# A change to a kernel

A Trainium2 kernel in raw Bass. Each change is traced through the code before it is run; then its result is given, and at the end why.

## The inputs

From the reference program:

~~~python
D_MODEL = 1024
BATCH = 1
SEQ = 512
DEPTH = 1
POOL_WINDOWS = (2, 4, 8, 16)
POOL_GROUPS = len(POOL_WINDOWS)
POOL_GROUP_W = 128
POOL_W = POOL_GROUPS * POOL_GROUP_W
N_HEADS = 8
HEAD_DIM = 64
N_KV_GROUPS = 2
HEADS_PER_GROUP = N_HEADS // N_KV_GROUPS
ATTN_W = N_HEADS * HEAD_DIM
KV_W = N_KV_GROUPS * HEAD_DIM
N_KV_SLOTS = 6
N_NSA_BRANCHES = 3
CMP_BLOCK = 32
CMP_STRIDE = 16
CMP_HIDDEN = 128
SEL_BLOCK = 64
N_SELECT = 16
WINDOW = 512
QUERY_CHUNK = 16
ROPE_THETA = 500000.0
ROT_DIM = HEAD_DIM // 4
N_MERGE = 2
D_FF = 2816
CONV_WIDTH = 3
IN_W = POOL_W + ATTN_W + N_KV_SLOTS * KV_W + N_HEADS * N_NSA_BRANCHES + N_MERGE * D_MODEL
RMS_EPS = 1e-6
NEG_INF = -1e30
SEL_FORCE = 1e9
DEPTH_2 = 2
CHUNK = 64
Q_BLOCK = 128
EPS = 1e-6
GLA_HEADS = 4
GLA_DK = 64
GLA_DV = 128
GLA_RANK = 16
GLA_TAU = 16.0
DSA_HEADS = 4
DSA_HD = 128
IDX_HEADS = 8
IDX_HD = 64
TOPK_MAX = 256
DIFF_HEADS = 4
DIFF_HD = 64
BR_W = 512
N_BRANCH = 3
N_IN = int(sum(SIZES))
F32 = jnp.float32
def setup_inputs(seed=0):
    out = dict(first_inputs(seed))
    for name, value in second_inputs(seed + 1).items():
        if name != "x":
            out[name + "_2"] = value
    return out
def setup_inputs(seed=0):
    import zlib
    import numpy as np
    out = dict(_drawn_inputs(seed))
    spreads = {}
    factors = {'q_norm_g': 8.0,
     'k_norm_g': 8.0,
     'conv_b': 8.0,
     'norm_g_2': 2.858,
     'gla_ba_2': 2.958,
     'gla_norm_g_2': 7.579,
     'dsa_qn_g_2': 8.0,
     'dsa_kn_g_2': 8.0,
     'diff_qn_g_2': 8.0,
     'diff_kn_g_2': 8.0,
     'diff_lq1_2': 3.294,
     'diff_lk1_2': 8.0,
     'diff_lk2_2': 8.0}
    for name, (base, spread) in spreads.items():
        noise = np.random.default_rng([zlib.crc32(name.encode()), seed]).standard_normal(out[name].shape)
        drawn = base * np.exp(spread * noise) if base else spread * noise
        out[name] = jnp.asarray(drawn.astype(out[name].dtype))
    for name, factor in factors.items():
        out[name] = (out[name] * factor).astype(out[name].dtype)
    return out
~~~

## The kernel

This version passes the check below. Parts that the changes do not touch are left out, as marked.

~~~python
from contextlib import ExitStack
import numpy as np
import concourse.bass as bass
from concourse import mybir
F32 = mybir.dt.float32
F32R = mybir.dt.float32r
BF16 = mybir.dt.bfloat16
I32 = mybir.dt.int32
ALU = mybir.AluOpType
ACT = mybir.ActivationFunctionType
AX = mybir.AxisListType
P = 128
S = 512
D = 1024
KT = D // P
QT = S // P
# ... lines 17 to 20 left out
N_CMP = 31
# ... lines 22 to 27 left out
CH = 64
LAYERS = 2
CHUNK = 2048
OFF = (0, 128, 384, 768)
TRI = 1280
KOFF = (0, 512, 896, 1152)
# ... lines 34 to 36 left out
V_QG, V_KG = 124, 125
V_PE = 128
V_GLA, V_DQ, V_DK, V_CQ, V_CK = 192, 194, 196, 198, 200
# ... lines 40 to 42 left out
C_ID, C_ONE, C_SUF = 0, 128, 256
C_INVF, C_IND, C_CNT = 384, 392, 394
C_VALID, C_EPS, C_ONES1, C_S128, C_S64 = 458, 459, 460, 461, 462
C_LINIT, C_1ML = 463, 465
C_E128 = 467
# ... lines 48 to 56 left out
BLOCK1 = [("u", 2, 2), ("cmp", 1, 2), ("q", 2, 4), ("ksw", 1, 4), ("vsw", 1, 4), ("nsag", 1, 1),
          ("mg", 8, 2), ("merge1", 4, 4), ("wout", 4, 2),
# ... lines 59 to 65 stand in the diff
    for name, n, per in sections:
        at[name] = (c, n, t, per)
# ... lines 68 to 74 left out
def section(name, l=None):
    if l is None:
        return POS1[name]
    c, n, t, per = POS2[name]
    return CHUNKS1 + CHUNKS2 * l + c, n, TILES1 + TILES2 * l + t, per
def two_block_kernel(nc, x_in, pos_in, w_in, vec_in, cst_in, msk_in, cmpw_in, small_in, out):
    with ExitStack() as ctx:
        def sb(name, shape, dt):
            return ctx.enter_context(nc.sbuf_tensor(name, shape, dt))
        def sem(name):
            return ctx.enter_context(nc.semaphore(name))
        xT = sb("xT", [P, KT, S], F32)
# ... lines 87 to 95 left out
        pp = [ctx.enter_context(nc.psum_tensor(f"pp{i}", [P, S], F32)) for i in range(2)]
        ps = [ctx.enter_context(nc.psum_tensor(f"ps{i}", [P, S], F32)) for i in range(2)]
        pt = [ctx.enter_context(nc.psum_tensor(f"pt{i}", [P, S], F32)) for i in range(2)]
        po = [ctx.enter_context(nc.psum_tensor(f"po{i}", [P, S], F32)) for i in range(2)]
        def wv(at, *dims):
            n = int(np.prod(dims))
            v = work[:, at:at + n]
            if len(dims) == 2:
                v = v.rearrange("p (a b) -> p a b", a=dims[0])
            elif len(dims) == 3:
                v = v.rearrange("p (a b c) -> p a b c", a=dims[0], b=dims[1])
            return v
        def rv(at, *dims):
            n = int(np.prod(dims))
            v = split[:, at:at + n]
            if len(dims) == 2:
                v = v.rearrange("p (a b) -> p a b", a=dims[0])
            elif len(dims) == 3:
                v = v.rearrange("p (a b c) -> p a b c", a=dims[0], b=dims[1])
            return v
        def col(c, n=1):
            return vec[:, c:c + n]
        def con(c, n=1):
            return cst[:, c:c + n]
        ident, ones, suf = (con(c, P) for c in (C_ID, C_ONE, C_SUF))
# ... lines 121 to 124 left out
        evac = sem("evac")
        const_in = sem("const_in")
        stage = {e: sem(f"stage_{e}") for e in ("pe", "act", "dve", "pool")}
        sq_ready, ss_done, root_ready = sem("sq_ready"), sem("ss_done"), sem("root_ready")
# ... lines 129 to 136 stand in the diff
        kvc_done = sem("kvc_done")
        sc_ready, mx_ready, ex_done = sem("sc_ready"), sem("mx_ready"), sem("ex_done")
# ... lines 139 to 143 left out
        part_hi = sem("part_hi")
# ... lines 145 to 149 left out
        y_ready, y_lo, m_lo = sem("y_ready"), sem("y_lo"), sem("m_lo")
# ... lines 151 to 153 left out
        suf_done, decayed, kdec_ready = sem("suf_done"), sem("decayed"), sem("kdec_ready")
        u_done, state_ready, gla_o = sem("u_done"), sem("state_ready"), sem("gla_o")
# ... lines 156 to 159 left out
        kr_ready, kc_out = sem("kr_ready"), sem("kc_out")
        t_done, t_hi, t_lo = sem("t_done"), sem("t_hi"), sem("t_lo")
# ... lines 162 to 168 stand in the diff
        def stage_end(eng, me):
            eng.drain().then_inc(stage[me], 1)
            stage_no[me] += 1
            for other in stage:
                if other != me:
                    eng.wait_ge(stage[other], stage_no[me])
# ... lines 175 to 186 left out
        def dve_conv(dve, c, slot):
            dve.wait_ge(w_hi, c + 1)
            nc.vector.tensor_tensor(wlo[:, slot, :], wraw[:, slot, :], whi[:, slot, :].bitcast(F32),
                                    ALU.subtract).then_inc(w_lo, 1)
# ... lines 191 to 201 left out
        def pe_fm(pe, name, l, h, kt, cols, ready=None, last_late=False, only=None):
# ... lines 203 to 270 left out
        def par_of(name, l):
            c, _, t, _ = section(name, l)
            return t % 2, c % 2
        def act_tiles(act, name, l, evacuate, only=None):
            c0, n, t0, per = section(name, l)
            par0, slot0 = par_of(name, l)
            def body(j):
                for k in range(min(2, n)):
                    for m in range(per):
                        t = t0 + (2 * j + k) * per + m
                        act.wait_ge(mm_done, t + 1)
                        evacuate(pp[(par0 + k * per + m) % 2], (2 * j + k) * per + m, m).then_inc(evac, 1)
                    act_next(act, name, l, c0 + 2 * j + k, (slot0 + k) % 2)
            if only is not None:
                body(only)
            else:
                pairs(act, max(1, n // 2), body, peel=is_last(name, l))
# ... lines 288 to 292 left out
        def dve_next(dve, name, l, after=None):
            c0, n, t0, per = section(name, l)
            _, slot0 = par_of(name, l)
            def body(j):
                for k in range(min(2, n)):
                    if not is_last(name, l) or c0 + 2 * j + k + 2 < CHUNKS:
                        dve_conv(dve, c0 + 2 * j + k + 2, (slot0 + k) % 2)
                    if after is not None:
                        for m in range(per):
                            after((2 * j + k) * per + m, t0 + (2 * j + k) * per + m)
            pairs(dve, max(1, n // 2), body, peel=is_last(name, l))
# ... lines 304 to 330 left out
        def inverse_root(dve, inv, root, squares, dim):
            nc.vector.reciprocal(inv, root)
            dve.drain()
            nc.vector.scalar_tensor_tensor(out=root, in0=inv, scalar=-0.5 / dim, in1=inv, op0=ALU.mult, op1=ALU.mult)
            dve.drain()
            nc.vector.scalar_tensor_tensor(out=root, in0=squares, scalar=EPS * dim, in1=root, op0=ALU.add, op1=ALU.mult)
            dve.drain()
            nc.vector.scalar_tensor_tensor(out=inv, in0=root, scalar=1.5, in1=inv, op0=ALU.add, op1=ALU.mult)
            dve.drain()
        def dve_norm(dve, n, gain):
# ... lines 341 to 345 left out
            for k in range(KT + 2):
                if k < KT:
                    nc.vector.scalar_tensor_tensor(out=wv(T_T + 512 * k, 512), in0=xT[:, k, :], scalar=gain(k),
                                                   in1=ps[1][:, :], op0=ALU.mult, op1=ALU.mult).then_inc(nrm_ready, 1)
# ... lines 350 to 354 left out
        def pool_norm(pool, n):
            for k in range(0, KT, 2):
                pool.wait_ge(nrm_hi, KT * n + k + 1)
                nc.gpsimd.tensor_tensor(hlo[:, k, :], wv(T_T + 512 * k, 512), hhi[:, k, :].bitcast(F32),
# ... lines 359 to 416 stand in the diff
        vc_f = wv(7296, P)
# ... lines 418 to 446 left out
        qr = [[rv(5120 + 1024 * b + 512 * y, 512) for y in range(2)] for b in range(2)]
        kr = [[rv(7168 + 1024 * b + 512 * y, 512) for y in range(2)] for b in range(2)]
# ... lines 449 to 455 stand in the diff
        sc_f = [None, wv(12800, 256), wv(13056, 384), wv(13440, S)]
# ... lines 457 to 459 left out
        ikr = [rv(4096 + 512 * y, 512) for y in range(2)]
        z_b, cq_tm, ck_tm, z_c = xT[:, 0:4, :], xT[:, 4:8, :], wv(4096, 4, S), wv(6144, 4, S)
# ... lines 462 to 468 stand in the diff
        dec_f, wa2_f = wv(14848, 2, 8), wv(12288, 256)
        ln_ss, ln_root, ln_inv = nst[:, 0:64], nst[:, 104:168], nst[:, 168:232]
# ... lines 471 to 608 left out
        def copy_to(dst, func=ACT.Copy, **kw):
            return lambda bank, n, m: nc.scalar.activation(tile(dst, n), bank[:, :], func, **kw)
        def tile(v, n):
            return v[:, n, :] if isinstance(n, int) else v[:, bass.ds(n, 1), :].rearrange("p a s -> p (a s)")
# ... lines 613 to 620 left out
        def act_branch(act, name, l, post0, branch, also=None):
            c0, n, t0, per = section(name, l)
            par0, slot0 = par_of(name, l)
            for k in range(n):
                for m in range(4):
                    tt = 4 * k + m
                    act.wait_ge(mm_done, t0 + tt + 1)
                    if tt >= 2:
                        act.wait_ge(post, post0 + tt - 1)
                    nc.scalar.activation(branch[:, m % 2, :], pp[(par0 + m) % 2][:, :], ACT.Copy).then_inc(evac, 1)
                    if also is not None:
                        also(tt)
                act_next(act, name, l, c0 + k, (slot0 + k) % 2)
# ... lines 634 to 653 left out
        def y_rows(g):
            return slice(64 * g, 64 * g + 64)
# ... lines 656 to 662 left out
        def pe_tm_tile(pe, name, l, n):
            c0, _, t0, _ = section(name, l)
            par0, slot0 = par_of(name, l)
            k, i = n // QT, n % QT
            if i == 0:
                pe.wait_ge(w_lo, c0 + k + 1)
            pe.wait_ge(evac, t0 + n - 1)
            wh, wl = weights((slot0 + k) % 2, KT, 256)
            tt = slice(i * P, i * P + P)
            for x in range(KT):
                last = three(pp[(par0 + n) % 2][:, 0:256], (hhi[:, x, tt], hlo[:, x, tt]), (wh[:, x, :], wl[:, x, :]),
                             x == 0, x == KT - 1)
            last.then_inc(mm_done, 1)
        def act_tm_tile(act, name, l, n, dst, func=ACT.Copy):
            c0, _, t0, _ = section(name, l)
            par0, slot0 = par_of(name, l)
            act.wait_ge(mm_done, t0 + n + 1)
            src = pp[(par0 + n) % 2][:, 0:256]
            if len(dst.shape) == 3:
                src = src.rearrange("p (h d) -> p h d", h=2)
            nc.scalar.activation(dst, src, func).then_inc(evac, 1)
            if n % QT == QT - 1:
                act_next(act, name, l, c0 + n // QT, (slot0 + n // QT) % 2)
        def by_head(v, n):
            return v.rearrange("p h (i d) -> p h i d", i=QT)[:, 2 * (n // QT):2 * (n // QT) + 2, n % QT, :]
        def by_token(v, n):
            return v[:, n % QT, 256 * (n // QT):256 * (n // QT) + 256]
# ... lines 690 to 692 left out
        def pe_t(pe, bank, src):
# ... lines 694 to 699 stand in the diff
        def dve_t(dve, n, parts, bank, gain):
            dve.wait_ge(t_hi, n + 1)
            nc.vector.scalar_tensor_tensor(out=parts[1], in0=bank[:, :], scalar=gain, in1=parts[0].bitcast(F32),
                                           op0=ALU.mult, op1=ALU.subtract).then_inc(t_lo, 1)
# ... lines 704 to 807 left out
        def dve_scale_row(dve, u, s, i):
# ... lines 809 to 813 left out
            piece = p_of(P_DSA, s % 2)[:, OFF[i]:OFF[i] + w]
# ... lines 815 to 817 left out
        def dve_sums(dve, base, parts, sq, ss):
            for h in range(4):
                dve.wait_ge(ln_sq, base + h + 1)
# ... lines 821 to 823 left out
        def dve_head_scale(dve, v, inv, parts):
            for h in range(4):
                piece = v[:, h, :].rearrange("p (a d) -> p a d", a=4 * parts)
                last = nc.vector.tensor_tensor(piece, piece, inv[:, 4 * parts * h:4 * parts * h + 4 * parts].unsqueeze(2)
                                               .broadcast_to([P, 4 * parts, P // parts]), ALU.mult)
# ... lines 829 to 837 stand in the diff
            pe_fm(pe, "iq", l, h, KT, 256, h_ready(pe, 2 + l))
            c0, n, t0, per = section("ikg", l)
# ... lines 840 to 868 left out
            for s in range(4 + 1):
                if s < 4:
                    pe.wait_ge(t_lo, tb + 2 * s + 2)
                for i in range(QT):
# ... lines 873 to 879 left out
                    if s >= 1 and i >= 1:
# ... lines 881 to 893 stand in the diff
                        pe_t(pe, po[s % 2], k_tm_l[:, s + 1, :])
# ... lines 895 to 906 stand in the diff
                if s < 4:
                    pe.wait_ge(t_lo, tb + 2 * s + 2)
                for i in range(QT):
# ... lines 910 to 913 left out
                        pe_tm_tile(pe, "gk", l, i)
# ... lines 915 to 928 left out
                    if s < 3 and i == 2:
                        pe.wait_ge(t_lo, tb + 2 * s + 3)
# ... lines 931 to 933 left out
                pe_tm_tile(pe, "gv", l, n)
# ... lines 935 to 939 left out
            last.then_inc(z_done, 1)
# ... lines 941 to 952 stand in the diff
            for hp in range(2):
                for i in range(QT):
# ... lines 955 to 962 stand in the diff
                    i, rows = c // 2, y_rows(c % 2)
                    if c >= 2:
                        pe.wait_ge(state_ready, 8 * l + c - 1)
                    for hp in range(2):
# ... lines 967 to 986 stand in the diff
        def act_layer(act, l):
            act_norm(act, 2 + l)
            c0, n, t0, per = section("iq", l)
            par0, slot0 = par_of("iq", l)
            for n in range(4):
                act.wait_ge(mm_done, t0 + n + 1)
                nc.scalar.activation(iqr[0][:, n, :], pp[(par0 + n) % 2][:, :], ACT.Copy).then_inc(part_hi, 1)
                if n % 2 == 1:
                    act_next(act, "iq", l, c0 + n // 2, (slot0 + n // 2) % 2)
            c0, _, t0, _ = section("ikg", l)
# ... lines 997 to 1004 left out
            nc.scalar.activation(ikr[0], ik_f, ACT.Copy).then_inc(part_hi, 1)
            act_next(act, "ikg", l, c0, slot0)
            act.wait_ge(x_kept, 16 * (l + 1))
            for p in range(12):
                name, dst = ("bq", q_tm_l) if p < 8 else ("bk", k_tm_l)
# ... lines 1010 to 1012 left out
            for x in range(4):
                nc.scalar.activation(xT[:, 4 + x, :], q_tm_l[:, x, :], ACT.Square).then_inc(ln_sq, 1)
# ... lines 1015 to 1017 left out
            for x in range(4):
# ... lines 1019 to 1025 stand in the diff
            act_tiles(act, "bz", l, copy_to(z_b, ACT.Silu))
            tb, v0, u0 = T_LAYER * l, U1 + 8 * l, U1 + 12 * l
            act_t(act, tb, qr[0][0], po[0], col(V_DQ + l))
            act_t(act, tb + 1, kr[0][0], po[1], col(V_DK + l))
            for s in range(4 + 1):
                for i in range(QT):
# ... lines 1032 to 1048 left out
                    if s < 3 and i == 1:
                        act_t(act, tb + 2 * s + 2, qr[(s + 1) % 2][0], po[s % 2], col(V_DQ + l))
# ... lines 1051 to 1066 stand in the diff
            tb, v0 = tb + 8, v0 + 4
            act_t(act, tb, qr[0][0], po[0], col(V_CQ + l))
            act_t(act, tb + 1, kr[0][0], po[1], col(V_CK + l))
            c0, _, t0, _ = section("cgate", l)
            par0, slot0 = par_of("cgate", l)
            for s in range(4 + 1):
                for i in range(QT):
                    if s < 4:
# ... lines 1075 to 1077 left out
                        if i % 2 == 1:
                            m = 2 * s + i // 2
                            act.wait_ge(mm_done, t0 + m + 1)
                            nc.scalar.activation(gate_c[m], pp[(par0 + m) % 2][:, :], ACT.Copy).then_inc(evac, 1)
# ... lines 1082 to 1084 left out
                        act_tm_tile(act, "gk", l, i, gk_f[:, i, :])
# ... lines 1086 to 1091 left out
                    if s < 3 and i == 2:
                        act_t(act, tb + 2 * s + 3, kr[(s + 1) % 2][0], po[s % 2], col(V_CK + l))
# ... lines 1094 to 1100 stand in the diff
                act_tm_tile(act, "gv", l, n, by_token(gv_f, n))
            nc.scalar.activation(xT[:, 0:4, :], xT[:, 0:4, :], ACT.Sigmoid)
# ... lines 1103 to 1107 left out
                act_tm_tile(act, "gv", l, n, by_token(gv_f, n))
            for x in range(4):
                act_t(act, tb + 8 + x, yr[0][:, x, :], D_BANKS[x], con(C_1ML + l))
            nc.scalar.activation(wv(4096, 4 * S), wv(4096, 4 * S), ACT.Sigmoid).then_inc(gates_in, 1)
            for n in range(6, 8):
                act_tm_tile(act, "gv", l, n, by_token(gv_f, n))
            act.drain()
            za = za_f.rearrange("p a b -> p (a b)")
# ... lines 1116 to 1142 stand in the diff
        def act_o(act, t):
            for g in range(2):
# ... lines 1145 to 1182 stand in the diff
            c0, _, t0, _ = section("iq", l)
            par0, slot0 = par_of("iq", l)
            for n in range(4):
                dve.wait_ge(part_hi, p0 + n + 1)
                nc.vector.tensor_tensor(iqr[1][:, n, :], pp[(par0 + n) % 2][:, :], iqr[0][:, n, :].bitcast(F32),
                                        ALU.subtract).then_inc(evac, 1)
                if n % 2 == 1:
                    dve_conv(dve, c0 + n // 2 + 2, (slot0 + n // 2) % 2)
            dve.wait_ge(part_hi, p0 + 5)
# ... lines 1192 to 1199 left out
            dve_sums(dve, 16 * l, 1, lambda x: xT[:, 4 + x, :], ln_ss[:, 0:16])
            dve_topk(dve, 1)
# ... lines 1202 to 1208 stand in the diff
            dve_head_scale(dve, q_tm_l, ln_inv[:, 0:16], 1)
            dve_head_scale(dve, k_tm_l, ln_inv[:, 16:32], 1).then_inc(ln_fin, 1)
            dve_topk(dve, 3)
            tb, v0, u0 = T_LAYER * l, U1 + 8 * l, U1 + 12 * l
# ... lines 1213 to 1240 left out
            def key_sums(j):
                if j < 4:
                    dve.wait_ge(ln_sq, 16 * l + 12 + j + 1)
                    nc.vector.tensor_reduce(ln_ss[:, 32 + 8 * j:40 + 8 * j], sq_c(4 + j).rearrange("p (a d) -> p a d", a=8),
                                            AX.X, ALU.add)
# ... lines 1246 to 1252 stand in the diff
            dve_head_scale(dve, cq_tm, ln_inv[:, 0:32], 2)
            dve_head_scale(dve, ck_tm, ln_inv[:, 32:64], 2).then_inc(ln_fin, 1)
            dve_next(dve, "cz", l)
            tb, v0 = tb + 8, v0 + 4
# ... lines 1257 to 1277 left out
                        dve_conv(dve, section("cgate", l)[0] + s + 1, (section("cgate", l)[0] + s + 1) % 2)
            dve_o_diff(dve, l, 3)
# ... lines 1280 to 1289 stand in the diff
            c0, slot0 = section("gv", l)[0], par_of("gv", l)[1]
# ... lines 1291 to 1298 left out
            dve.drain()
# ... lines 1300 to 1310 stand in the diff
                    dve.wait_ge(gla_o, 8 * l + c - 1)
                for hp in range(2):
# ... lines 1313 to 1315 left out
                    else:
# ... lines 1317 to 1331 stand in the diff
        def dve_o_diff(dve, l, s):
            dve.wait_ge(pv_done, U1 + 8 * l + 4 + s + 1)
            nc.vector.tensor_tensor(o_tm[:, s, :].rearrange("p (a d) -> p a d", a=QT),
# ... lines 1335 to 1341 stand in the diff
            p0 = PART1 + PART_LAYER * l
# ... lines 1343 to 1354 left out
            for k in range(12):
                low_part(c0 + k + 2)
                if k == 6:
                    pool.wait_ge(evac, section("bgate", l)[2])
                    v_ring(v0)
                if k == 7:
                    v_ring(v0 + 1)
# ... lines 1362 to 1374 stand in the diff
            c0 = section("cgate", l)[0]
            for s in range(4):
# ... lines 1377 to 1387 stand in the diff
                stage_end(pool, "pool")
        def act_ff(act, r, k):
            n = sum(ROUNDS[:r]) + k
            act.wait_ge(ff_conv, n + 1)
            nc.scalar.activation(sg_f[:, k % 2, :], cv_f[:, k % 2, :], ACT.Sigmoid).then_inc(ff_sig, 1)
            act.wait_ge(ff_prod, n + 1)
            nc.scalar.activation(mr[0][:, k, :], gp_f[:, k, :], ACT.Copy).then_inc(ff_hi, 1)
        @block.tensor
        def _(pe):
# ... lines 1397 to 1958 left out
def _stream(a):
# ... lines 1960 to 1965 left out
    def columns(m, width=256):
        for c in range(0, m.shape[1], width):
            put(m[:, c:c + width])
# ... lines 1969 to 1984 left out
    first = 0
# ... lines 1986 to 1990 left out
    for l in range(LAYERS):
        w, br = a["w_in_2"][l], a["w_br_2"][l]
        gate = w[:, 6232:]
# ... lines 1994 to 2005 left out
        columns(w[:, 5720:6232])
# ... lines 2007 to 2014 stand in the diff
        columns(a["w_out_2"][l])
# ... lines 2016 to 2026 left out
    for i, gain in enumerate([a["q_norm_g"][0], *a["k_norm_g"][0]]):
# ... lines 2028 to 2101 left out
~~~

## The check

Each version is built for the chip and then run in the instruction-level simulator with its race detector on. The run must end, and the outputs must be finite and agree with the reference within bounds. A version can fail by a data race, a semaphore race, a deadlock, NaN or inf, wrong values, a read of memory that it has not written, or a refusal by the build. The simulator fills memory that was never written with NaN and refuses most reads of bytes that still belong to an earlier tile.

## Change 1, to the kernel above

~~~diff
--- before.py
+++ after.py
@@ -59,7 +59,7 @@
           ("up0", 8, 2), ("down0", 4, 2), ("up1", 8, 2), ("down1", 4, 2), ("up2", 6, 2), ("down2", 4, 2)]
 BLOCK2 = [("iq", 2, 2), ("ikg", 1, 1), ("bq", 2, 4), ("bk", 2, 4), ("bv", 2, 4), ("bgate", 4, 2), ("bz", 2, 2),
           ("cq", 2, 4), ("ck", 2, 4), ("cv", 2, 4), ("bbr", 2, 4), ("cz", 2, 4), ("cgate", 4, 2),
-          ("gk", 1, 4), ("gv", 2, 4), ("cbr", 2, 4), ("gq", 1, 2), ("gz", 2, 2), ("agate", 4, 2), ("abr", 2, 4),
+          ("gk", 1, 4), ("gv", 2, 4), ("gq", 1, 2), ("cbr", 2, 4), ("gz", 2, 4), ("agate", 4, 2), ("abr", 2, 4),
           ("wout2", 4, 2)]
 def positions(sections):
     at, c, t = {}, 0, 0
@@ -129,8 +129,6 @@
         nrm_ready, nrm_hi = sem("nrm_ready"), sem("nrm_hi")
         inv_ready, inv_spread = sem("inv_ready"), sem("inv_spread")
         h_even, h_odd = sem("h_even"), sem("h_odd")
-        hn_sq, hn_ss, hn_root, hn_out = sem("hn_sq"), sem("hn_ss"), sem("hn_root"), sem("hn_out")
-        hn_inv, hn_bc = sem("hn_inv"), sem("hn_bc")
         post = sem("post")
         rope_red, rope_sin = sem("rope_red"), sem("rope_sin")
         cmp_in, blk_ready, hid_done, hid_out = sem("cmp_in"), sem("blk_ready"), sem("hid_done"), sem("hid_out")
@@ -162,7 +160,7 @@
         ln_sq, ln_sum, ln_rt, ln_fin = sem("ln_sq"), sem("ln_sum"), sem("ln_rt"), sem("ln_fin")
         ix_acc, sel_ready, x_kept = sem("ix_acc"), sem("sel_ready"), sem("x_kept")
         o_turned, o_sq, o_sum, o_gated = sem("o_turned"), sem("o_sq"), sem("o_sum"), sem("o_gated")
-        y_scaled, gates_in = sem("y_scaled"), sem("gates_in")
+        go_out, y_scaled, gates_in = sem("go_out"), sem("y_scaled"), sem("gates_in")
         p_ready, x_back, yp_lo, kcd_ready = sem("p_ready"), sem("x_back"), sem("yp_lo"), sem("kcd_ready")
         stage_no = {e: 0 for e in stage}
         block = ctx.enter_context(nc.Block())
@@ -359,58 +357,6 @@
                                         ALU.subtract).then_inc(h_even, 1)
         def h_ready(pe, n):
             return lambda x: pe.wait_ge(h_odd if x % 2 else h_even, KT // 2 * n + x // 2 + 1)
-        def scale_order(items):
-            return (0, 4, 1, 5, 2, 6, 3, 7) if len(items) == 8 else range(len(items))
-        def act_squares(act, base, items, sq, bufs, first=0):
-            act.drain()
-            for s in range(first, len(items)):
-                src, width = items[s][0:2]
-                if s >= bufs:
-                    act.wait_ge(hn_ss, base + s - bufs + 1)
-                nc.scalar.activation(wv(sq + 512 * (s % bufs), 512)[:, 0:width], src, ACT.Square).then_inc(hn_sq, 1)
-        def act_roots(act, base, items, root):
-            dim = items[0][3]
-            rows = 8 * P // dim
-            act.wait_ge(hn_ss, base + len(items))
-            nc.scalar.activation(wv(root, 512)[0:rows, :], po[1][0:rows, :], ACT.Sqrt, scale=1.0 / dim,
-                                 bias=con(C_EPS)[0:rows, :]).then_inc(hn_root, 1)
-        def act_hn(act, base, call, items, sq, root):
-            act_squares(act, base, items, sq, 2)
-            act_roots(act, base, items, root)
-        def pe_sums(pe, base, items, sq, bufs):
-            for s, (_, width, _, dim, _, _) in enumerate(items):
-                pe.wait_ge(hn_sq, base + s + 1)
-                pick = con(C_E128 + 7 - s, 8)
-                nc.tensor.matmul(po[1][0:pick.shape[1], 0:width], pick, wv(sq + 512 * (s % bufs), 512)[:, 0:width],
-                                 start=(s == 0), stop=(s == len(items) - 1)).then_inc(hn_ss, 1)
-        def pe_spread(pe, base, call, rbase, items, inv, spread_at):
-            pe.wait_ge(hn_inv, call + 1)
-            for s in range(len(items)):
-                item = scale_order(items)[s]
-                _, width, _, dim, _, spread = items[item]
-                if s >= 2:
-                    pe.wait_ge(hn_out, base + s - 1)
-                rows, lhs = 8, con(spread + item)[0:8, :].broadcast_to([8, P])
-                nc.tensor.matmul(ps[s % 2][:, 0:width], lhs, wv(inv, 512)[0:rows, 0:width], start=True,
-                                 stop=True).then_inc(hn_bc, 1)
-        def pe_hn(pe, base, call, rbase, items, sq, inv):
-            pe_sums(pe, base, items, sq, 2)
-            pe_spread(pe, base, call, rbase, items, inv, inv + 1024)
-        def dve_inverse(dve, call, items, root, inv):
-            dim = items[0][3]
-            rows = 8 * P // dim
-            dve.wait_ge(hn_root, call + 1)
-            inverse_root(dve, wv(inv, 512)[0:rows, :], wv(root, 512)[0:rows, :], po[1][0:rows, :], dim)
-            dve.drain().then_inc(hn_inv, 1)
-        def dve_scale(dve, base, rbase, items, tmp):
-            for s, item in enumerate(scale_order(items)):
-                src, width, gain, _, tables, _ = items[item]
-                dve.wait_ge(hn_bc, base + s + 1)
-                nc.vector.scalar_tensor_tensor(out=src, in0=src, scalar=gain, in1=ps[s % 2][:, 0:width], op0=ALU.mult,
-                                               op1=ALU.mult).then_inc(hn_out, 1)
-        def dve_hn(dve, base, call, rbase, items, root, inv, tmp):
-            dve_inverse(dve, call, items, root, inv)
-            dve_scale(dve, base, rbase, items, tmp)
         u_f, q_f, kcv_f, k_tm = wv(0, 4, S), wv(2048, 4, S), wv(4096, 2, S), wv(5120, 4, 256)
         q_tm, tm_sq = xT[:, 0:4, :], [xT[:, 4 + b, :] for b in range(2)]
         v_f, g_f = wv(6144, 4, 256), wv(7168, 4, 24)
@@ -449,7 +395,7 @@
         vr = [[rv(9216 + 1024 * b + 512 * y, 4, P) for y in range(2)] for b in range(2)]
         yr = [rv(0, 4, S), rv(2048, 4, S)]
         yp = [rv(5120, 4, S), rv(7168, 4, S)]
-        mr = [rv(0, KT, S), rv(4096, KT, S)]
+        mr = [rv(0, 2 * KT * S).rearrange("p (x y s) -> p y x s", y=2, s=S)[:, y, :, :] for y in range(2)]
         merged = wv(0, KT, S)
         q_tm_l, k_tm_l, c_f = wv(4096, 4, S), wv(6144, 4, S), wv(8192, 4, S)
         relu_f = [wv(10240 + 512 * b, S) for b in range(4)]
@@ -462,7 +408,9 @@
         o_tm, osq_f = xT[:, 4:8, :], wv(14848, S)
         p2_f = [wv(12800 + 512 * b, S) for b in range(2)]
         gate_c = [xT[:, j, :] for j in range(4)] + [wv(4096 + 512 * j, S) for j in range(4)]
-        a_f, z_f, gate_f, br2_f = wv(4096, 4, S), wv(6144, 4, S), wv(8192, KT, S), wv(12288, 2, S)
+        a_f, z_a, br2_f, gsq_f = wv(4096, 4, S), wv(8192, 4, S), wv(12288, 2, S), wv(13312, S)
+        gate_a = [wv(6144 + 512 * j, S) for j in range(4)] + [wv(10240 + 512 * j, S) for j in range(4)]
+        ya = [rv(7168 + 2048 * y, 4, S) for y in range(2)]
         gq_f, kd_f, za_f, la_f = wv(6144, 2, S), wv(7168, 4, 256), wv(8192, 4, 256), wv(9216, 4, 256)
         gv_f, gk_f = wv(10240, 4, S), wv(13824, 4, 256)
         st_f = [wv(12288 + 512 * b, 2, 256) for b in range(2)]
@@ -694,6 +642,10 @@
             for i in range(QT):
                 last = nc.tensor.transpose(bank[:, i * P:i * P + P], src[:, i * P:i * P + P], ident)
             last.then_inc(t_done, 1)
+        def pe_t_tokens(pe, bank, src, hd):
+            for i in range(QT):
+                last = nc.tensor.transpose(bank[:, i * P:i * P + P], src[:, i, hd * P:hd * P + P], ident)
+            last.then_inc(t_done, 1)
         def act_t(act, n, dst, bank, gain):
             act.wait_ge(t_done, n + 1)
             nc.scalar.activation(dst, bank[:, :], ACT.Copy, scale=gain).then_inc(t_hi, 1)
@@ -829,9 +781,7 @@
             return last
         def y_parts(pe, n):
             return lambda k, x: pe.wait_ge(y_lo, 4 + 4 * n + x + 1)
-        def gla_items(l):
-            return [(a_f[:, t, :], S, col(V_GLA + l), P, None, C_ID) for t in range(4)]
-        T_LAYER = 20
+        T_LAYER = 24
         D_BANKS = (po[0], po[1], ps[0], ps[1])
         def pe_layer(pe, l):
             pe_norm(pe, 2 + l)
@@ -881,13 +831,13 @@
                         if i == 1:
                             pe.wait_ge(v_in, 8 * l + s)
                             if s == 4:
-                                pe.wait_ge(y_ready, 8 * l + 2)
+                                pe.wait_ge(y_ready, 4 * l + 2)
                         pe_pv(pe, v0 + s - 1, i - 1, vr[(s - 1) % 2], po[(s - 1) % 2], i == 1, False)
                     if s >= 1:
                         pe_turn(pe, v0 + s - 1, i, p_of(P_DSA, (s - 1) % 2))
                     if s < 3 and i == 1:
                         if s == 2:
-                            pe.wait_ge(y_ready, 8 * l + 1)
+                            pe.wait_ge(y_ready, 4 * l + 1)
                         pe_t(pe, po[s % 2], q_tm_l[:, s + 1, :])
                     if s < 3 and i == 2:
                         pe.wait_ge(t_lo, tb + 2 * s + 3)
@@ -895,12 +845,12 @@
             pe_pv(pe, v0 + 3, 3, vr[1], po[1], False, True)
             for n in range(4, 8):
                 pe_tm_tile(pe, "cv", l, n)
-            pe_branch(pe, "bbr", l, lambda k: yr, y_parts(pe, 2 * l))
+            pe_branch(pe, "bbr", l, lambda k: yr, y_parts(pe, l))
             for n in range(8):
                 pe_tm_tile(pe, "cz", l, n)
             tb, v0 = tb + 8, v0 + 4
             pe.wait_ge(ln_fin, 2 * l + 2)
-            pe.wait_ge(y_ready, 8 * l + 4)
+            pe.wait_ge(y_ready, 4 * l + 4)
             pe_t(pe, po[0], cq_tm[:, 0, :])
             pe_t(pe, po[1], ck_tm[:, 0, :])
             for s in range(4 + 1):
@@ -941,12 +891,13 @@
             for n in range(4, 6):
                 pe_tm_tile(pe, "gv", l, n)
             for x in range(4):
-                pe.wait_ge(y_scaled, 4 * l + x + 1)
+                pe.wait_ge(y_scaled, 8 * l + x + 1)
                 pe_t(pe, D_BANKS[x], o_tm[:, x, :])
             for n in range(6, 8):
                 pe_tm_tile(pe, "gv", l, n)
-            pe_branch(pe, "cbr", l, lambda k: yr, lambda k, x: pe.wait_ge(t_lo, tb + 8 + x + 1))
+            pe_fm(pe, "gq", l, h, KT, 256)
             pe.wait_ge(g_la, l + 1)
+            pe.wait_ge(t_lo, tb + 12)
             for i in range(QT):
                 nc.tensor.matmul(pt[i // 2][:, 256 * (i % 2):256 * (i % 2) + 256], suf, la_f[:, i, :], start=True,
                                  stop=True)
@@ -955,8 +906,7 @@
                     last = nc.tensor.matmul(po[0][:, 8 * hp + 2 * i:8 * hp + 2 * i + 2], la_f[:, i, hp * P:hp * P + P],
                                             con(C_IND, 2), start=True, stop=True)
             last.then_inc(suf_done, 1)
-            pe_fm(pe, "gq", l, h, KT, 256)
-            pe.wait_ge(evac, section("gz", l)[2])
+            pe_branch(pe, "cbr", l, lambda k: yr, lambda k, x: pe.wait_ge(t_lo, tb + 8 + x + 1))
             pe.wait_ge(kdec_ready, l + 1)
             for c in range(8 + 1):
                 if c < 8:
@@ -967,20 +917,24 @@
                         last = nc.tensor.matmul(pt[c % 2][:, 256 * hp:256 * hp + 256], kd_f[rows, i, hp * P:hp * P + P],
                                                 gv_f[rows, i, 256 * hp:256 * hp + 256], start=True, stop=True)
                     last.then_inc(u_done, 1)
+                    pe_tm_tile(pe, "gz", l, c)
                 if c >= 1:
+                    i, bank = (c - 1) // 2, D_BANKS[2 * ((c - 1) % 2) + (c - 1) // 2 % 2]
                     pe.wait_ge(state_ready, 8 * l + c)
+                    if c >= 5:
+                        pe.wait_ge(go_out, 8 * l + c - 4)
                     for hd in range(4):
                         rows = y_rows(hd % 2)
-                        last = nc.tensor.matmul(D_BANKS[hd][:, CH * (c - 1):CH * c],
+                        last = nc.tensor.matmul(bank[:, P * hd:P * hd + P], gq_f[rows, hd // 2, P * i:P * i + P],
                                                 st_f[(c - 1) % 2][rows, hd // 2, P * (hd % 2):P * (hd % 2) + P],
-                                                gq_f[rows, hd // 2, CH * (c - 1):CH * c], start=True, stop=True)
+                                                start=True, stop=True)
                     last.then_inc(gla_o, 1)
-            stage_end(pe, "pe")
-            pe_hn(pe, 4 * l, l, 0, gla_items(l), 6144, 6144 + 1536)
-            stage_end(pe, "pe")
-            pe_fm(pe, "gz", l, h, KT, 256)
-            pe_fm(pe, "agate", l, h, KT, 256)
-            pe_branch(pe, "abr", l, lambda k: yr, y_parts(pe, 2 * l + 1))
+            pe_fm(pe, "agate", l, h, KT, 256, only=0)
+            pe.wait_ge(y_scaled, 8 * l + 8)
+            for x in range(4):
+                pe_t_tokens(pe, D_BANKS[x], a_f, x)
+            pe_fm(pe, "agate", l, h, KT, 256, only=1)
+            pe_branch(pe, "abr", l, lambda k: ya, lambda k, x: pe.wait_ge(t_lo, tb + 12 + x + 1))
             pe_fm(pe, "wout2", l, mr, KT, 256, lambda x: pe.wait_ge(m_lo, KT * (1 + l) + x + 1))
             if l == LAYERS - 1:
                 stage_end(pe, "pe")
@@ -1019,7 +973,7 @@
                 nc.scalar.activation(xT[:, x, :], k_tm_l[:, x, :], ACT.Square).then_inc(ln_sq, 1)
             for n in range(8):
                 act_tm_tile(act, "bv", l, n, by_token(c_f, n))
-            act.wait_ge(ln_sum, 3 * l + 1)
+            act.wait_ge(ln_sum, 4 * l + 1)
             nc.scalar.activation(ln_root[:, 0:32], ln_ss[:, 0:32], ACT.Sqrt, scale=1.0 / P,
                                  bias=con(C_EPS)).then_inc(ln_rt, 1)
             act_tiles(act, "bgate", l, copy_to(merged, ACT.Sigmoid))
@@ -1051,16 +1005,16 @@
                     if s < 3 and i == 2:
                         act_t(act, tb + 2 * s + 3, kr[(s + 1) % 2][0], po[s % 2], col(V_DK + l))
             act.wait_ge(pv_done, v0 + 3)
-            act_y(act, 2 * l, 0, 3)
+            act_y(act, l, 0, 3)
             act_tm_tile(act, "cv", l, 4, by_token(c_f, 4))
-            act_y(act, 2 * l, 3, 4)
+            act_y(act, l, 3, 4)
             for n in range(5, 8):
                 act_tm_tile(act, "cv", l, n, by_token(c_f, n))
                 nc.scalar.activation(sq_c(n - 5), cq_tm[:, n - 5, :], ACT.Square).then_inc(ln_sq, 1)
             nc.scalar.activation(sq_c(3), cq_tm[:, 3, :], ACT.Square).then_inc(ln_sq, 1)
             act_branch(act, "bbr", l, POST_BR(l, 0), br2_f, lambda tt: tt < 4 and nc.scalar.activation(
                 sq_c(4 + tt), ck_tm[:, tt, :], ACT.Square).then_inc(ln_sq, 1))
-            act.wait_ge(ln_sum, 3 * l + 2)
+            act.wait_ge(ln_sum, 4 * l + 2)
             nc.scalar.activation(ln_root, ln_ss, ACT.Sqrt, scale=1.0 / 64, bias=con(C_EPS)).then_inc(ln_rt, 1)
             for n in range(8):
                 act_tm_tile(act, "cz", l, n, by_token(z_c, n), ACT.Silu)
@@ -1094,7 +1048,7 @@
             act.dma_start(wa2_f, small_in[:, 6 * P + 256 * l:6 * P + 256 * l + 256]).then_inc(wa2_in, 16)
             for n in range(2):
                 act_tm_tile(act, "gv", l, n, by_token(gv_f, n))
-            act.wait_ge(ln_sum, 3 * l + 3)
+            act.wait_ge(ln_sum, 4 * l + 3)
             nc.scalar.activation(ln_root[:, 0:16], ln_ss[:, 0:16], ACT.Sqrt, scale=1.0 / P,
                                  bias=con(C_EPS)).then_inc(ln_rt, 1)
             for n in range(2, 4):
@@ -1116,27 +1070,39 @@
             nc.scalar.activation(za, za, ACT.Exp, scale=-1.0)
             act.drain()
             nc.scalar.activation(za, za, ACT.Ln, bias=con(C_ONES1)).then_inc(g_exp, 1)
-            act_branch(act, "cbr", l, POST_BR(l, 1), br2_f)
+            act_tiles(act, "gq", l, copy_to(gq_f, scale=0.125))
             act.wait_ge(suf_done, l + 1)
             for x in range(2):
                 nc.scalar.activation(za_f[:, 2 * x:2 * x + 2, :].rearrange("p a b -> p (a b)"), pt[x][:, :], ACT.Exp)
             nc.scalar.activation(dec_f, po[0][:, 0:16].rearrange("p (a b) -> p a b", a=2), ACT.Exp)
             act.drain().then_inc(decayed, 1)
-            act_tiles(act, "gq", l, copy_to(gq_f, scale=0.125))
-            act.wait_ge(gla_o, 8 * l + 8)
-            for hd in range(4):
-                nc.scalar.activation(a_f[:, hd, :], D_BANKS[hd][:, :], ACT.Copy)
-            stage_end(act, "act")
-            act.dma_start(xT[:, :, :], out).then_inc(x_back, 16)
-            act_hn(act, 4 * l, l, gla_items(l), 6144, 6144 + 1024)
-            stage_end(act, "act")
-            act_tiles(act, "gz", l, copy_to(z_f, ACT.Silu))
-            act_y(act, 2 * l + 1, 0, 4)
-            act_tiles(act, "agate", l, copy_to(gate_f, ACT.Sigmoid))
-            act_branch(act, "abr", l, POST_BR(l, 2), br2_f)
-            for x in range(KT):
+            act_branch(act, "cbr", l, POST_BR(l, 1), br2_f)
+            for c in range(8 + 1):
+                if c < 8:
+                    act_tm_tile(act, "gz", l, c, by_token(z_a, c), ACT.Silu)
+                if c == 1:
+                    act.wait_ge(post, POST_BR(l, 2))
+                    act.dma_start(xT[:, :, :], out).then_inc(x_back, 16)
+                if c >= 1:
+                    i, rows = (c - 1) // 2, y_rows((c - 1) % 2)
+                    bank = D_BANKS[2 * ((c - 1) % 2) + i % 2]
+                    act.wait_ge(gla_o, 8 * l + c)
+                    nc.scalar.activation(a_f[rows, i, :], bank[rows, :], ACT.Copy).then_inc(go_out, 1)
+            act.wait_ge(ln_sum, 4 * l + 4)
+            nc.scalar.activation(ln_root[:, 0:16], ln_ss[:, 0:16], ACT.Sqrt, scale=1.0 / P,
+                                 bias=con(C_EPS)).then_inc(ln_rt, 1)
+            def gate(bank, n, m):
+                return nc.scalar.activation(gate_a[n], bank[:, :], ACT.Sigmoid)
+            act_tiles(act, "agate", l, gate, only=0)
+            for x in range(4):
+                act_t(act, tb + 12 + x, ya[0][:, x, :], D_BANKS[x], col(V_GLA + l))
+            act_tiles(act, "agate", l, gate, only=1)
+            def merged_hi(x):
                 act.wait_ge(post, POST_BR(l, 2) + x + 1)
                 nc.scalar.activation(mr[0][:, x, :], merged[:, x, :], ACT.Copy).then_inc(part_hi, 1)
+            act_branch(act, "abr", l, POST_BR(l, 2), br2_f, lambda tt: tt >= 2 and merged_hi(tt - 2))
+            merged_hi(6)
+            merged_hi(7)
             act_tiles(act, "wout2", l, copy_to(prod_f))
             if l == LAYERS - 1:
                 stage_end(act, "act")
@@ -1145,38 +1111,29 @@
                 act.wait_ge(o_done, 2 * t + g + 1)
                 nc.scalar.activation(q_f[y_rows(g), t, :], po[g][y_rows(g), :], ACT.Copy).then_inc(o_out, 1)
         def act_y(act, n, x0, x1):
-            src = z_b if n % 2 == 0 else a_f
             for x in range(x0, x1):
                 act.wait_ge(y_ready, 4 * n + x + 1)
-                nc.scalar.activation(yr[0][:, x, :], src[:, x, :], ACT.Copy).then_inc(part_hi, 1)
+                nc.scalar.activation(yr[0][:, x, :], z_b[:, x, :], ACT.Copy).then_inc(part_hi, 1)
         def pool_y(pool, n, hi0):
-            src = z_b if n % 2 == 0 else a_f
             for x in range(4):
                 pool.wait_ge(part_hi, hi0 + x + 1)
-                nc.gpsimd.tensor_tensor(yr[1][:, x, :], src[:, x, :], yr[0][:, x, :].bitcast(F32),
+                nc.gpsimd.tensor_tensor(yr[1][:, x, :], z_b[:, x, :], yr[0][:, x, :].bitcast(F32),
                                         ALU.subtract).then_inc(y_lo, 1)
         def POST_BR(l, b):
             return 16 + 24 * l + 8 * b
         PART1 = 4 + KT
-        PART_LAYER = 5 + 8 + KT
+        PART_LAYER = 5 + 4 + KT
         def dve_branch(dve, name, l, b, also=None):
             c0, n, t0, per = section(name, l)
             _, slot0 = par_of(name, l)
             for k in range(n):
                 for m in range(4):
                     j = 4 * k + m
-                    gate = (merged[:, j, :], gate_c[j], gate_f[:, j, :])[b]
+                    gate = (merged[:, j, :], gate_c[j], gate_a[j])[b]
                     gated_add(dve, t0, b == 0, gate, br2_f, j, m % 2, merged[:, j, :])
                     if also is not None:
                         also(j)
                 dve_conv(dve, c0 + k + 2, (slot0 + k) % 2)
-        def dve_y(dve, z_name, gate_name, l):
-            c0, n, t0, per = section(z_name, l)
-            def after(nn, t):
-                dve.wait_ge(evac, t + 1)
-                nc.vector.tensor_tensor(tile(a_f, nn), tile(a_f, nn), tile(z_f, nn), ALU.mult).then_inc(y_ready, 1)
-            dve_next(dve, z_name, l, after)
-            dve_next(dve, gate_name, l)
         def dve_layer(dve, l):
             dve_norm(dve, 2 + l, lambda k: col(V_N2 + 8 * l + k))
             p0 = PART1 + PART_LAYER * l
@@ -1202,7 +1159,7 @@
             dve_sums(dve, 16 * l + 4, 1, lambda x: xT[:, x, :], ln_ss[:, 16:32])
             dve.drain().then_inc(ln_sum, 1)
             dve_topk(dve, 2)
-            dve.wait_ge(ln_rt, 3 * l + 1)
+            dve.wait_ge(ln_rt, 4 * l + 1)
             inverse_root(dve, ln_inv[:, 0:32], ln_root[:, 0:32], ln_ss[:, 0:32], P)
             nc.vector.tensor_tensor(ln_inv[:, 16:32], ln_inv[:, 16:32], con(C_S128).broadcast_to([P, 16]), ALU.mult)
             dve.drain()
@@ -1246,7 +1203,7 @@
                 if j == 3:
                     dve.drain().then_inc(ln_sum, 1)
             dve_branch(dve, "bbr", l, 0, key_sums)
-            dve.wait_ge(ln_rt, 3 * l + 2)
+            dve.wait_ge(ln_rt, 4 * l + 2)
             inverse_root(dve, ln_inv, ln_root, ln_ss, 64)
             nc.vector.tensor_tensor(ln_inv[:, 32:64], ln_inv[:, 32:64], con(C_S64).broadcast_to([P, 32]), ALU.mult)
             dve.drain()
@@ -1280,10 +1237,10 @@
             dve_conv(dve, section("gk", l)[0] + 2, section("gk", l)[0] % 2)
             dve_o_sum(dve, l, 3)
             dve.drain().then_inc(ln_sum, 1)
-            dve.wait_ge(ln_rt, 3 * l + 3)
+            dve.wait_ge(ln_rt, 4 * l + 3)
             inverse_root(dve, ln_inv[:, 0:16], ln_root[:, 0:16], ln_ss[:, 0:16], P)
             for x in range(4):
-                dve.wait_ge(o_gated, 4 * l + x + 1)
+                dve.wait_ge(o_gated, 8 * l + x + 1)
                 piece = o_tm[:, x, :].rearrange("p (a d) -> p a d", a=QT)
                 nc.vector.tensor_tensor(piece, piece, ln_inv[:, 4 * x:4 * x + 4].unsqueeze(2).broadcast_to([P, QT, P]),
                                         ALU.mult).then_inc(y_scaled, 1)
@@ -1300,11 +1257,12 @@
             nc.vector.tensor_tensor(la_f, la_f, za_f, ALU.subtract)
             dve.drain()
             nc.vector.tensor_scalar(la_f, la_f, 1.0 / 16, None, ALU.mult).then_inc(g_la, 1)
+            dve_next(dve, "gq", l)
+            dve.wait_ge(decayed, l + 1)
+            nc.vector.tensor_tensor(kd_f, gk_f, za_f, ALU.mult).then_inc(kdec_ready, 1)
             dve.wait_ge(gates_in, l + 1)
             dve_branch(dve, "cbr", l, 1)
-            dve.wait_ge(decayed, l + 1)
-            nc.vector.tensor_tensor(kd_f, gk_f, za_f, ALU.mult).then_inc(kdec_ready, 1)
-            dve_next(dve, "gq", l)
+            c0, slot0 = section("gz", l)[0], par_of("gz", l)[1]
             for c in range(8):
                 dve.wait_ge(u_done, 8 * l + c + 1)
                 if c >= 2:
@@ -1317,15 +1275,37 @@
                         nc.vector.scalar_tensor_tensor(out=new, in0=st_f[(c - 1) % 2][:, hp, :], scalar=dec_f[:, hp, c:c + 1],
                                                        in1=pt[c % 2][:, 256 * hp:256 * hp + 256], op0=ALU.mult, op1=ALU.add)
                 dve.drain().then_inc(state_ready, 1)
-            stage_end(dve, "dve")
-            dve_hn(dve, 4 * l, l, 0, gla_items(l), 6144 + 1024, 6144 + 1536, 6144 + 2048)
-            stage_end(dve, "dve")
-            dve_y(dve, "gz", "agate", l)
+                if c == 4:
+                    dve_conv(dve, c0 + 2, slot0)
+                if c in (5, 7):
+                    dve_gla_sum(dve, l, (c - 5) // 2)
+            for i in range(2, QT):
+                dve_gla_sum(dve, l, i)
+            dve.drain().then_inc(ln_sum, 1)
+            dve_conv(dve, c0 + 3, (slot0 + 1) % 2)
+            dve.wait_ge(ln_rt, 4 * l + 4)
+            inverse_root(dve, ln_inv[:, 0:16], ln_root[:, 0:16], ln_ss[:, 0:16], P)
+            for i in range(QT):
+                dve.wait_ge(o_gated, 8 * l + 4 + i + 1)
+                piece = a_f[:, i, :].rearrange("p (a d) -> p a d", a=4)
+                nc.vector.tensor_tensor(piece, piece, ln_inv[:, 4 * i:4 * i + 4].unsqueeze(2).broadcast_to([P, 4, P]),
+                                        ALU.mult).then_inc(y_scaled, 1)
+            c0, slot0 = section("agate", l)[0], par_of("agate", l)[1]
+            for k in range(2):
+                dve_conv(dve, c0 + k + 2, (slot0 + k) % 2)
+            for x in range(4):
+                dve_t(dve, tb + 12 + x, [y[:, x, :] for y in ya], D_BANKS[x], col(V_GLA + l))
+            for k in range(2):
+                dve_conv(dve, c0 + k + 4, (slot0 + k) % 2)
             dve_branch(dve, "abr", l, 2)
             dve.wait_ge(x_back, 16 * (l + 2))
             dve_next(dve, "wout2", l, lambda n, t: dve_add_x(dve, prod_f, n, t))
             if l == LAYERS - 1:
                 stage_end(dve, "dve")
+        def dve_gla_sum(dve, l, i):
+            dve.wait_ge(o_sq, 8 * l + 4 + i + 1)
+            nc.vector.tensor_reduce(ln_ss[:, 4 * i:4 * i + 4], gsq_f.rearrange("p (a d) -> p a d", a=4), AX.X,
+                                    ALU.add).then_inc(o_sum, 1)
         def dve_y_dsa(dve, l, s):
             dve.wait_ge(pv_done, U1 + 8 * l + s + 1)
             nc.vector.tensor_tensor(z_b[:, s, :], po[s % 2][:, :], z_b[:, s, :], ALU.mult).then_inc(y_ready, 1)
@@ -1335,7 +1315,7 @@
                                     po[s % 2][:, :].rearrange("p (a d) -> p a d", a=QT),
                                     r1[s % 2].unsqueeze(2).broadcast_to([P, QT, P]), ALU.mult).then_inc(o_turned, 1)
         def dve_o_sum(dve, l, s):
-            dve.wait_ge(o_sq, 4 * l + s + 1)
+            dve.wait_ge(o_sq, 8 * l + s + 1)
             nc.vector.tensor_reduce(ln_ss[:, 4 * s:4 * s + 4], osq_f.rearrange("p (a d) -> p a d", a=QT), AX.X,
                                     ALU.add).then_inc(o_sum, 1)
         def pool_layer(pool, l):
@@ -1362,13 +1342,13 @@
             v_ring(v0 + 2)
             v_ring(v0 + 3)
             pool.wait_ge(pv_done, v0 + 4)
-            pool_y(pool, 2 * l, p0 + 5)
+            pool_y(pool, l, p0 + 5)
             pool.wait_ge(evac, section("bbr", l)[2])
             v_ring(v0 + 4)
             v_ring(v0 + 5)
             def gated(s):
                 pool.wait_ge(o_turned, 4 * l + s + 1)
-                pool.wait_ge(o_sum, 4 * l + s)
+                pool.wait_ge(o_sum, 8 * l + s)
                 nc.gpsimd.tensor_tensor(osq_f, o_tm[:, s, :], o_tm[:, s, :], ALU.mult).then_inc(o_sq, 1)
                 o3 = o_tm[:, s, :].rearrange("p (a d) -> p a d", a=QT)
                 nc.gpsimd.tensor_tensor(o3, o3, z_c[:, :, s * P:s * P + P], ALU.mult).then_inc(o_gated, 1)
@@ -1377,11 +1357,15 @@
                 if s < 2:
                     v_ring(v0 + 6 + s)
                 gated(s)
-            for _ in range(2):
-                stage_end(pool, "pool")
-            pool_y(pool, 2 * l + 1, p0 + 9)
+            for i in range(QT):
+                pool.wait_ge(go_out, 8 * l + 2 * i + 2)
+                pool.wait_ge(o_sum, 8 * l + 4 + i)
+                nc.gpsimd.tensor_tensor(gsq_f, a_f[:, i, :], a_f[:, i, :], ALU.mult).then_inc(o_sq, 1)
+            pool.wait_ge(evac, section("agate", l)[2])
+            for i in range(QT):
+                nc.gpsimd.tensor_tensor(a_f[:, i, :], a_f[:, i, :], z_a[:, i, :], ALU.mult).then_inc(o_gated, 1)
             for x in range(KT):
-                pool.wait_ge(part_hi, p0 + 13 + x + 1)
+                pool.wait_ge(part_hi, p0 + 9 + x + 1)
                 nc.gpsimd.tensor_tensor(mr[1][:, x, :], merged[:, x, :], mr[0][:, x, :].bitcast(F32),
                                         ALU.subtract).then_inc(m_lo, 1)
             if l == LAYERS - 1:
@@ -2007,8 +1991,8 @@
         columns(gate[:, 2048:3072])
         columns(w[:, 256:512])
         columns(w[:, 512:1024])
+        columns(w[:, 0:256])
         columns(br[2], 512)
-        columns(w[:, 0:256])
         columns(w[:, 1040:1552])
         columns(gate[:, 0:1024])
         columns(br[0], 512)
~~~

### Trace

1. Hunks in order.
   - BLOCK2: `gq` moves ahead of `cbr`; `gz` goes from 2x2 to 2x4 tiles. `_stream` moves `w[:, 0:256]` ahead of `br[2]`.
   - The `hn_*` semaphores and helpers go; `go_out` is added.
   - `mr` becomes interleaved in `split[0:8192]`. `gate_f` and `z_f` give way to `z_a` (8192..10240), `gate_a` (6144..8192, 10240..12288), `gsq_f` (13312..13824) and `ya` (split 7168..11264).
   - `pe_t_tokens` is added; `T_LAYER` is 24.
   - PE: y counts are 4 per layer, gq comes early, and gz tiles sit in the state loop. GLA output is token-major in one bank per chunk, then transposed. Two stage ends go.
   - ACT: the same order, with the xT reload at c == 1, the fourth `ln_root`, and `merged_hi` inside abr.
   - DVE: GLA sums, scale and conversions. Pool: squares and gating; two stage ends go.
   - Counts: `PART_LAYER` 17, `ln_sum`/`ln_rt` 4, `o_sq`/`o_sum`/`o_gated`/`y_scaled` 8 per layer.

2. Weight order. Relative chunks are gk 0, gv 1-2, gq 3, cbr 4-5, gz 6-7, agate 8-11, abr 12-13, wout2 14-17. The stream puts `w[:, 0:256]` third after gk and gv, which matches. Printed DVE conversions: gk 2; `dve_next(dve, "gq", l)` 5; cbr 6, 7; `if c == 4` 8; after `ln_sum` 9; agate 10, 11, then `c0 + k + 4` 12, 13; abr 14, 15. The conversions of 3 and 4 are in lines 1291-1298, left out; those positions do not move. Slots follow chunk parity, since +2 and +4 keep it. gz now has 8 tiles, and every section here has an even tile count, so `pp` parity stays consistent.

3. Counts per layer. `part_hi`: 4 + 1 + 4 + 8 = 17; merged starts at p0 + 9, as Pool waits. `y_ready` and `y_lo`: 4, with waits at 4l and `y_parts(pe, l)`. `t_done`: 8 + 8 + 4 + 4 = 24, the new ones at tb + 12 with tb already advanced by 8. `ln_sum` gets four increments, and its waits are 4l + 1 to 4l + 4. `o_sq`: 4 from `gated` and 4 from GLA; `o_sum`: 4 from `dve_o_sum` and 4 from GLA. Each engine loses two stage ends, so the stage counts balance.

4. gq early. Is `gq_f` (6144..7168) written over `z_c` while Pool still reads it? The four `o_gated` feed `y_scaled`, then the PE transposes, and ACT's `act_t` waits for them before the gq tiles. PE then waits for `g_la`, which ACT's Ln, ahead of the gq evacuations, makes possible; gq fills two `pp` banks without needing it. The `la_f` matmuls with `con(C_IND, 2)` write `po[0]`, whose earlier transpose must be read: `pe.wait_ge(t_lo, tb + 12)` covers that.
   The removed wait on `evac` guarded PE's read of `gq_f`. Now ACT evacuates gq before `decayed`, DVE waits for `decayed` before `kdec_ready`, and PE waits for that. Closed.

5. State loop, first trips. c = 0: PE writes u in `pt[0]`, then gz tile 0. ACT puts it at 8192..8448, inside `za_f`. Could kd still be reading `za_f`? `kdec_ready` rides on that multiply and precedes PE's tile. `la_f` was read by earlier PE matmuls, and PE completes in order.
   c = 1: PE waits for state_ready 1 and writes D_BANKS[0] = `po[0]`. ACT's read of `dec_f` from it precedes `decayed`. ACT writes `a_f` over `gate_c[4]`, but `act.wait_ge(post, POST_BR(l, 2))` has seen all eight cbr additions. `st_f` overlaps `br2_f`; DVE writes it only after finishing cbr.

6. Middle trips. Banks for c - 1 = 0, 1, 2, 3, 4 are po0, ps0, po1, ps1, po0. At c = 5 the wait is go_out 8l + 1, the copy out of po0. DVE at c = 4 waits for chunk 8's high part, which ACT makes after gz tile 3; PE issues that tile at c = 3, and ACT needs only gla_o 2 before it. DVE at c = 5 needs o_sq 8l + 5, from go_out 8l + 2. At c = 7 it needs o_sq 8l + 6, from go_out 4, reached by ACT at its c = 4 after gz tile 4. PE has issued all of these. No cycle appears.

7. Last trips. PE c = 8 needs state 8, incremented before DVE's sum at c = 7. go_out 8 then frees Pool's i = 3, DVE's sum 3, `ln_sum`, then `ln_rt`. DVE converts chunk 9 before that wait, using ACT's high part from gz tile 7. Conversions 10 and 11 precede `dve_t`, so PE's `only=1` is fed; 12 and 13 need ACT's `only=1` to finish, and it needs neither.

8. Orientation. The lhsT is gq [64, 128 tokens] and the rhs is state [64, 128], giving tokens by dv. Only rows `y_rows((c - 1) % 2)` are copied, and they belong to that chunk. The discarded rows are finite. `start=True` four times in one bank clears bits, but nothing accumulates.

9. Are different row tiles writing one bank? Heads alternate `rows = y_rows(hd % 2)`, K partitions 0-63 and 64-127, now into one `bank`; before, each head had its own. The Trainium skill's PSUM page says TensorE writes from different row tiles into one bank and quadrant can collide and need software ordering. No wait stands between the four matmuls. Columns are disjoint and one in-order engine issues them, so a detector of overlapping accesses finds none. Whether the simulator models row-tile concurrency is not shown. This stays a possible fault.

10. Norm and gating. Pool squares `a_f` before multiplying by `z_a`; `gsq_f` reuse waits for `o_sum`. The wait on evac at agate's t0 covers all z tiles. ln_ss[4i + hd] matches inv[4i..4i+4] over heads. The gain V_GLA becomes per partition after the transpose, applied in both `act_t` and `dve_t`. The transposes reuse D_BANKS after y_scaled 8, which implies go_out 8.

11. `gate_a` covers `gq_f`, `kd_f` and `gv_f`. ACT writes it after gla_o 8, when all PE reads are finished. `ln_root` is rewritten after `ln_sum`, which follows DVE's earlier inverse.

12. xT reload. Its last readers are gate_c (post) and the `o_tm` transposes (t_done seen by `act_t`). Pool's and DVE's accesses precede `y_scaled`. DVE waits for `x_back` before adding.

13. Can `mr` overwrite `ya` during abr? At tt = 7, `merged_hi(5)` writes 5120..5632 and Pool's part ends at 6144, both below 7168. `merged_hi(6)` ends, with its low part, at 7168. `merged_hi(7)` at 7168..8192 waits for the last post, after all abr matmuls. The end of `ya` at 11264 is already reached by `vr`. Apart from the one in `act_ff`, block 1's uses of `mr` are left out.

14. Weighing. The reordering is consistent in counts, slots and lifetimes. The riskiest new lifetime is `z_a` over `za_f`, closed by `pe.wait_ge(kdec_ready, l + 1)`. The one unresolved hazard is the shared bank across row tiles in step 9, which would appear as a PSUM conflict if the simulator models it. A pass is the likelier forecast.

Verdict before the run: it passes the check (chance of passing: 77 in 100).

### Result

The version failed with a data race.

~~~text
PsumBankConflict: PSUM bank conflict (core 0): PE WRITE(po0) and the earlier PE WRITE(po0) both use PSUM bank 6, partitions 0-31, and nothing orders them: the earlier instruction is PE instruction #6863 and engine PE is only synchronized with PE instructions through #6812. PSUM collision: two Tensor Engine matmuls from different row tiles (stationary operands at SBUF partitions 0 and 64, tiling mode 64x128) write the same PSUM bank quadrant (partitions 0-127 and 0-127) without ordering. The PE array runs different row tiles of one tiling mode concurrently; on trn2 this is NRT error 1004 (PSUM_COLLISION) at 4 or more fp32 columns per matmul and silently wrong sums at 1-2 columns.
Prior Instruction I-6626 :  PE Matmult wait:S[state_ready]>=1 out=[dt.float32@po0_set:[[512, 128], [1, 128]]] in=[dt.float32@work_set+12288:[[15360, 64], [1, 128]], dt.float32@work_set+6144:[[15360, 64], [1, 128]]] start_tensor_calc=True stop_tensor_calc=True tile_size=(64, 128) tile_position=(0, 0) 
Current Instruction I-6627 :  PE Matmult out=[dt.float32@po0_set+128:[[512, 128], [1, 128]]] in=[dt.float32@work_set+995456:[[15360, 64], [1, 128]], dt.float32@work_set+989184:[[15360, 64], [1, 128]]] start_tensor_calc=True stop_tensor_calc=True tile_size=(64, 128) tile_position=(64, 0) 
~~~

## Trying a fix

Step 9 of the trace names this fault. I-6626 and I-6627 are heads 0 and 1 at `c == 1`: their operands start at SBUF partitions 0 and 64, and both write `po0`, bank 6, with no wait between. The fix gives each row tile of this loop its own bank.

~~~diff
--- before.py
+++ after.py
@@ -920,11 +920,12 @@
                     pe_tm_tile(pe, "gz", l, c)
                 if c >= 1:
-                    i, bank = (c - 1) // 2, D_BANKS[2 * ((c - 1) % 2) + (c - 1) // 2 % 2]
+                    i, pair = (c - 1) // 2, 2 * ((c - 1) % 2)
                     pe.wait_ge(state_ready, 8 * l + c)
-                    if c >= 5:
-                        pe.wait_ge(go_out, 8 * l + c - 4)
+                    if c >= 3:
+                        pe.wait_ge(go_out, 8 * l + c - 2)
                     for hd in range(4):
                         rows = y_rows(hd % 2)
-                        last = nc.tensor.matmul(bank[:, P * hd:P * hd + P], gq_f[rows, hd // 2, P * i:P * i + P],
+                        last = nc.tensor.matmul(D_BANKS[pair + hd % 2][:, P * hd:P * hd + P],
+                                                gq_f[rows, hd // 2, P * i:P * i + P],
                                                 st_f[(c - 1) % 2][rows, hd // 2, P * (hd % 2):P * (hd % 2) + P],
                                                 start=True, stop=True)
@@ -1086,7 +1087,11 @@
                 if c >= 1:
                     i, rows = (c - 1) // 2, y_rows((c - 1) % 2)
-                    bank = D_BANKS[2 * ((c - 1) % 2) + i % 2]
                     act.wait_ge(gla_o, 8 * l + c)
-                    nc.scalar.activation(a_f[rows, i, :], bank[rows, :], ACT.Copy).then_inc(go_out, 1)
+                    for g in range(2):
+                        bank = D_BANKS[2 * ((c - 1) % 2) + g]
+                        dst = a_f[rows, i, :].rearrange("p (a g d) -> p g a d", a=2, g=2)[:, g, :, :]
+                        src = bank[rows, :].rearrange("p (a g d) -> p g a d", a=2, g=2)[:, g, :, :]
+                        copied = nc.scalar.activation(dst, src, ACT.Copy)
+                    copied.then_inc(go_out, 1)
             act.wait_ge(ln_sum, 4 * l + 4)
             nc.scalar.activation(ln_root[:, 0:16], ln_ss[:, 0:16], ACT.Sqrt, scale=1.0 / P,
~~~

Even heads now write only `po[0]` or `ps[0]`, odd heads only `po[1]` or `ps[1]`, so no bank receives both row tiles in the loop. Banks return after two chunks, hence `go_out` at `c - 2`; ACT reaches that count from `gla_o` and gz tiles already issued, so no cycle arises. The count stays eight per layer. The new strided copies and later faults in the large reordering, hidden so far, are the risks. Chance of passing: 77 in 100.

The patched version passed the check.

The passing run confirms the cause: with a bank for each row tile the collision is gone, and no second fault showed; the patched version was not run on a chip. The patch cures the fault and keeps the token-major output. It gives up slack: PE now waits for the copy of two chunks before, not four. Issuing both even heads first and putting a completion wait on PE before the odd heads would be another way to mend it, keeping one bank per chunk; it was not run.

## Why change 1 failed

The deciding rule comes from the Trainium skill's PSUM page: different row tiles of one tiling mode may not write one bank and quadrant at the same time, and software has to keep them apart. Disjoint columns do not help. The page gives the error from 4 fp32 columns upward, and silently wrong sums at 1 or 2; each of these matmuls writes 128, so a chip is exposed too. Before the change `D_BANKS[hd]` gave every head its own bank.

The trace in hindsight. Step 9 reached the pair and kept it as a possible fault, but discounted it: "Columns are disjoint and one in-order engine issues them, so a detector of overlapping accesses finds none." That assumed that collisions go by bytes and that issue order on PE separates the writes. The page it cited puts the collision per bank and quadrant, so disjoint columns in the same bank and quadrants are no protection.

The printed code was enough to decide: 128 columns per head, `rows = y_rows(hd % 2)` alternating, and no wait among the four matmuls. Step 14 called the hazard unresolved yet forecast a pass.

Step 8's remark on `start=True` concerns accumulation bits only and says nothing about concurrent writes. The `z_a` over `za_f` lifetime that step 14 thought riskiest is the same in the patched version, still behind `pe.wait_ge(kdec_ready, l + 1)`, and it passed.

To carry over. When a change packs matmul outputs that had separate PSUM banks into one bank, list the start partition of each stationary operand. Matmuls of less than full K in different row tiles of one tiling mode, whose outputs would share a bank and a quadrant, need separate banks, or a wait or an explicit drain between them, even with disjoint columns on the one PE queue.
